# A change to a kernel

A Trainium2 kernel in raw Bass. Each change is traced through the code before it is run; then its result is given, and at the end why.

## The inputs

From the reference program:

~~~python
D_MODEL = 1024
BATCH = 1
SEQ = 512
DEPTH = 2
SSM_GROUP = 16
N_GROUPS = D_MODEL // SSM_GROUP
SSM_STATE = 64
N_HEADS = 16
HEAD_DIM = D_MODEL // N_HEADS
ATTN_DIM = N_HEADS * HEAD_DIM
D_FF = 4 * D_MODEL
Q_BLOCK = 128
N_A_LAYERS = DEPTH // 2
N_B_LAYERS = DEPTH - N_A_LAYERS
RMS_EPS = 1e-6
DT_MIN = 1e-3
DT_MAX = 1e-1
DEPTH_2 = 1
MEM_LEN = 256
DIFF_HEADS = 8
DIFF_HEAD_DIM = 64
DIFF_V_DIM = 2 * DIFF_HEAD_DIM
DIFF_QK_WIDTH = DIFF_HEADS * 2 * DIFF_HEAD_DIM
DIFF_WIDTH = DIFF_HEADS * DIFF_V_DIM
CONV_WIDTH = D_MODEL
CONV_K = 3
MEM_HEADS = 4
MEM_HEAD_DIM = 256
MEM_WIDTH = MEM_HEADS * MEM_HEAD_DIM
N_BRANCH = 3
D_FF_2 = 4 * D_MODEL
NORM_EPS = 1e-6
MASK_VALUE = -1e30
SPLIT_SIZES = (DIFF_QK_WIDTH, DIFF_QK_WIDTH, DIFF_WIDTH, 3 * CONV_WIDTH, MEM_WIDTH, N_BRANCH * D_MODEL)
SPLIT_POINTS = tuple(int(v) for v in np.cumsum(SPLIT_SIZES)[:-1])
PROJ_WIDTH = int(sum(SPLIT_SIZES))
_drawn_inputs = setup_inputs
def setup_inputs(seed=0):
    out = dict(first_inputs(seed))
    for name, value in second_inputs(seed + 1).items():
        if name != "x":
            out[name + "_2"] = value
    return out
def setup_inputs(seed=0):
    import zlib
    import numpy as np
    out = dict(_drawn_inputs(seed))
    spreads = {}
    factors = {'ssm_a_re': 64.0,
     'norm_mem_g_2': 8.0,
     'q_norm_g_2': 6.577,
     'k_norm_g_2': 6.163,
     'lam_k1_2': 2.997,
     'lam_q2_2': 24.141,
     'lam_k2_2': 64.0,
     'subln_g_2': 11.855,
     'mq_norm_g_2': 8.0,
     'mk_norm_g_2': 8.0,
     'norm_mlp_g_2': 3.802}
    for name, (base, spread) in spreads.items():
        noise = np.random.default_rng([zlib.crc32(name.encode()), seed]).standard_normal(out[name].shape)
        drawn = base * np.exp(spread * noise) if base else spread * noise
        out[name] = __import__('jax').numpy.asarray(drawn.astype(out[name].dtype))
    for name, factor in factors.items():
        out[name] = (out[name] * factor).astype(out[name].dtype)
    return out
~~~

## The kernel

This version passes the check below. Parts that the changes do not touch are left out, as marked.

~~~python
import math
from contextlib import ExitStack
import numpy as np
import concourse.bass as bass
from concourse import mybir
F32 = mybir.dt.float32
F32R = mybir.dt.float32r
ACT = mybir.ActivationFunctionType
ALU = mybir.AluOpType
AX = mybir.AxisListType
P = 128
D = 1024
L = 512
KC = D // P
TB = L // P
DFF = 4 * D
QUARTERS = DFF // D
EPS = 1e-6
G = 64
GC = 16
NS = 64
CH = P // GC
NK = L // CH
GB = 8
BATCHES = G // GB
# ... lines 26 to 30 left out
HD = 64
DH = 8
MH = 4
ML = 256
MB = ML // P
STAGES = [("glu", 16)]
for _m in ("mlp1", "mlp2", "mlp3"):
    if _m == "mlp2":
# ... lines 39 to 45 stand in the diff
for _n, _c in STAGES:
# ... lines 47 to 52 stand in the diff
PERS = [D, 256, 128]
# ... lines 54 to 56 left out
        self.at, self.idx, self.it, self.body = at, idx, it, body
    def done(self, d=0):
        n = self.at + d + 1
        return n if self.it is None else self.it * self.body + n
# ... lines 61 to 63 left out
    def chunk(self, per=1):
        n = self.idx // per
        return n if self.it is None else self.it * (self.body // per) + n
# ... lines 67 to 69 left out
    def up(self, sem, by=1):
        self.n[sem] = self.n.get(sem, 0) + by
        return self.now(sem)
    def now(self, sem, d=0):
        n = self.n.get(sem, 0) + d
        return n if self.it is None or not self.per.get(sem) else self.it * self.per[sem] + n
def loop(eng, cnt, times, per):
    before = {s: cnt.n.get(s, 0) for s in per}
# ... lines 78 to 84 left out
def slabs(eng, cnt, name, per, body=4, peel=0):
    first, count = FIRST[name], COUNT[name]
# ... lines 87 to 98 left out
def two_blocks(nc, a):
    ctx = ExitStack()
    base = 16512
    KB = 1024
    def at(name, off, shape, dt=F32):
        return nc.alloc_sbuf_tensor_at(name, [P] + list(shape), dt, offset=base + off)
    R = at("resid", 0, [KC, L])
    raw = at("w_raw", 16 * KB, [RAW, D])
    WH = at("w_hi", 32 * KB, [2, D], F32R)
    WL = at("w_lo", 40 * KB, [2, D], F32R)
    M = at("merged", 48 * KB, [KC, L])
    P1, P2, P3, P4 = (64 + 32 * i for i in range(4))
    XH, XL = at("x_hi", P1 * KB, [KC, L], F32R), at("x_lo", (P1 + 16) * KB, [KC, L], F32R)
    AH, AL = at("a_hi", P2 * KB, [KC, L], F32R), at("a_lo", (P2 + 16) * KB, [KC, L], F32R)
    QH, QL = at("q_hi", P3 * KB, [KC, L], F32R), at("q_lo", (P3 + 16) * KB, [KC, L], F32R)
    KH, KL = at("k_hi", P4 * KB, [KC, L], F32R), at("k_lo", (P4 + 16) * KB, [KC, L], F32R)
# ... lines 115 to 127 left out
    D_PL, D_PH = at("dif_pl", 53 * KB, [NE], F32R), at("dif_ph", 58 * KB, [NE], F32R)
# ... lines 129 to 139 stand in the diff
        so += nbytes
        assert so <= 192 * KB, so
        return at(name, so - nbytes, shape, dt)
    U = ss("ssm_u", G * NK * 4, [G, NK])
    V = ss("ssm_v", G * NK * 4, [G, NK])
    S = ss("ssm_s", G * NK * 4, [G, NK])
    soS = so - G * NK * 4
    Bre, Bim = (at(n, soS + i * G * GC * 4, [G, GC]) for i, n in enumerate(("b_re", "b_im")))
# ... lines 148 to 153 stand in the diff
    KP = ss("ssm_kp", 2 * GB * (2 * CH - 1) * GC * 4, [2, GB, 2 * CH - 1, GC])
# ... lines 155 to 166 left out
    so = 192 * KB
# ... lines 168 to 175 left out
    RB = sm("rms", [L])
    T, T2, SQ, ACC, PSQ = (sm(n, [L]) for n in ("t", "t2", "sq", "acc", "psq"))
    VAL = at("val", (P2 + 28) * KB, [L])
    ident = sm("ident", [P])
    onesd = sm("ones", [P])
    bo64 = sm("ones64", [P])
    bo16 = PSQ[:, 0:P]
    maskr, identr = sm("mask_r", [P], F32R), sm("ident_r", [P], F32R)
    VECT, COLT = sm("vecs", [len(VECS), KC]), sm("cols", [len(COLS)])
    vec = {n: VECT[:, i, :] for i, n in enumerate(VECS)}
    col = {n: COLT[:, i:i + 1] for i, n in enumerate(COLS)}
    lamv = at("lam_v", (P4 + 31) * KB, [4 * HD])
    mx, sums, rs = sm("mx", [2, TB]), sm("sums", [2, TB]), sm("rs", [2, TB])
    lam2, nlam, epsc = sm("lam2", [2]), sm("nlam", [1]), sm("epsc", [len(PERS) + 1])
    vec["final_mix"] = sm("final_mix", [KC])[:]
    MBUF = (T, VAL, at("val2", (P2 + 24) * KB, [L]), at("val3", (P2 + 30) * KB, [L]))
# ... lines 192 to 197 stand in the diff
        for i, n in enumerate(names.split()):
# ... lines 199 to 201 left out
    with ctx:
        LIN = [pb("lin0"), pb("lin1")]
        SCP = ctx.enter_context(nc.psum_tensor("sc", [P, 2 * 512], F32))
        SC = [SCP[:, 0:512], SCP[:, 512:1024], pb("sc2")]
        CS = [SC[0][:, 0:P], SC[2][:, 0:2 * P], SC[0][:, P:L], SC[1][:]]
        BANKS = ((3,), (2, 0), (1,))
        TRP = ctx.enter_context(nc.psum_tensor("tr", [P, 2 * 512], F32))
        TR = [TRP[:, 0:512], TRP[:, 512:1024], pb("tr2")]
        AUX = TR[2]
        MS = [SC[qb // 2][:, qb % 2 * ML:(qb % 2 + 1) * ML] for qb in range(TB)]
        MO = (SC[2], TR[2])
        XTP, YTP = (LIN[i][:].rearrange("p (j g) -> p j g", j=CH) for i in range(2))
        TW = SCP[:].rearrange("p (g j c) -> p g j c", g=GB, j=CH)
# ... lines 215 to 221 stand in the diff
        s_raw = [sem(f"raw_full{i}") for i in range(RAW)]
        s_hi, s_lo = sem("w_hi_done"), sem("w_lo_done")
        s_used, s_evac = sem("slab_used"), sem("slab_evac")
        s_x, s_hid = sem("x_ready"), sem("hid_ready")
        s_t, s_h = sem("t_ready"), sem("h_ready")
        s_step, s_astep, s_pstep = sem("dve_step"), sem("act_step"), sem("pool_step")
        s_in = [sem(f"in{i}") for i in range(7)]
        s_out = sem("out_written")
        s_ss, s_ms, s_v, s_rt = sem("sumsq_ready"), sem("meansq_ready"), sem("var_ready"), sem("root_ready")
        s_sig, s_sq, s_tp = sem("sig_ready"), sem("square_ready"), sem("transposed")
# ... lines 232 to 236 left out
        s_ph, s_pl, s_o, s_oh = sem("probs_hi"), sem("probs_lo"), sem("attn_out"), sem("attn_hi")
        s_tab, s_b0, s_cl, s_wt, s_wtt, s_wi = (sem(n) for n in ("tables_ready", "b0_ready", "cl_ready", "wt_ready", "wt_transposed", "wi_ready"))
        s_k, s_kp, s_vk, s_vr, s_yk = (sem(n) for n in ("kernels_done", "kp_ready", "inflow_done", "inflow_read", "within_done"))
        s_mt = [sem(f"mt_full{i}") for i in range(2)]
        s_u, s_usq, s_usum = (sem(n) for n in ("u_ready", "u_squares", "u_sum"))
        s_pow, s_xt, s_kd = (sem(n) for n in ("powers_ready", "power_tables", "kp_d_added"))
        s_mid, s_state, s_y2, s_z = (sem(n) for n in ("block_states_ready", "states_ready", "y2_done", "z_ready"))
# ... lines 244 to 249 stand in the diff
        block = ctx.enter_context(nc.Block())
# ... lines 251 to 258 left out
        def _(sp):
            def load(slot, slab, full):
# ... lines 261 to 275 stand in the diff
                             a["z"][h * D // ZP:(h + 1) * D // ZP].rearrange("(n p) t -> p n t", p=P)).then_inc(s_zb[h], 16)
            for h in range(ZP):
                sp.wait_ge(s_z, (h + 1) * BATCHES // ZP)
# ... lines 279 to 316 left out
        def _(pe):
# ... lines 318 to 337 left out
            def chunks(n=KC, per=1):
                x0 = c.now(s_x)
                c.up(s_x, n)
                return lambda k: x0 + per * (k + 1)
            def stage(name, xh, xl, cols=L, ready=None, norm=False, mid=None, mid_at=3):
                first = ready is not None
                second = None
                for sl in slabs(pe, c, name, {}, peel=int(first)):
                    if second is not None:
                        linear(sl, xh, xl, cols, second, None, 2)
                    else:
# ... lines 349 to 364 stand in the diff
                    last = nc.tensor.transpose(TRP[:, g * P:(g + 1) * P], WT[:, g, :, :].rearrange("p j c -> p (j c)"), ident[:])
# ... lines 366 to 381 stand in the diff
                if b:
# ... lines 383 to 386 left out
                                            CL[:, at_g, :, :].rearrange("p j c -> p (j c)"), start=True, stop=True)
# ... lines 388 to 393 stand in the diff
                last.then_inc(s_yk, 1)
            pe.wait_ge(s_b0, 2)
            def keep_clock(bank, n):
                for _ in range(n):
                    nc.tensor.matmul(bank[:], ident[:], U[:, 0:GB, :].rearrange("p g k -> p (g k)"), start=True, stop=True)
# ... lines 399 to 406 left out
                last.then_inc(s_y2, 1)
# ... lines 408 to 425 stand in the diff
            keep_clock(WB[7], 1)
# ... lines 427 to 641 left out
            def mixed(name, xh, xl):
                for sl in slabs(pe, c, name, {}, peel=1):
                    if sl.idx % 2 == 0:
                        linear(sl, XH, XL)
                    else:
                        if sl.idx == 1:
# ... lines 648 to 676 stand in the diff
                if h + 1 < MH:
# ... lines 678 to 690 left out
                for j in range(2):
                    cols = slice((2 * h + j) * P, (2 * h + j + 1) * P)
                    for kb in range(MB):
                        nc.tensor.matmul(MO[j][:], MVH[:, kb, cols], M_PH[:, kb, :], start=(kb == 0), stop=False)
# ... lines 695 to 702 stand in the diff
            c = Counts()
            def split_hi(sl):
                if sl.at + 2 >= NSLAB: return
                b, r = (sl.at + 2) % 2, (sl.at + 2) % RAW
                act.wait_ge(s_raw[r], sl.raw_full(2))
                if sl.at >= 0:
                    act.wait_ge(s_used, sl.done())
                nc.scalar.activation(WH[:, b, :], raw[:, r, :], ACT.Copy).then_inc(s_hi, 1)
            def f32(ap):
                return ap.bitcast(F32)
            def hi(dst, src, scale=1.0):
                nc.scalar.activation(dst, src, ACT.Copy, scale=scale).then_inc(s_h, 1)
# ... lines 715 to 719 left out
            def root_and_half_square(y, ms, t, per):
                root(y, ms, per)
                act.wait_ge(s_rt, c.now(s_rt))
# ... lines 723 to 734 stand in the diff
            nc.scalar.activation(SA["er"], SA["zr"], ACT.Exp).then_inc(s_astep, 1)
            act.wait_ge(s_v, c.up(s_v))
            nc.scalar.activation(SA["sin"], SA["th"], ACT.Sin).then_inc(s_astep, 1)
            nc.scalar.activation(SA["cos"], SA["ph"], ACT.Sin).then_inc(s_astep, 1)
# ... lines 739 to 745 stand in the diff
                j = slice(first, first + CH)
                nc.scalar.activation(x[top], LR[top, j, :], ACT.Copy).then_inc(s_xt, 1)
# ... lines 748 to 760 stand in the diff
                    act.wait_ge(s_vk, b - 1)
                for j in range(2):
# ... lines 763 to 773 stand in the diff
                if b >= 2:
                    act.wait_ge(s_mt[b % 2], 16 * CH * (b // 2))
                for j in range(2):
                    nc.scalar.activation(KP[0:GC, b % 2, 4 * j:4 * j + 4, CH - 1:, :].rearrange("p g j c -> p g (j c)"),
# ... lines 778 to 787 stand in the diff
                    nc.scalar.activation(Y[:, b * GB:(b + 1) * GB, :].rearrange("p g k -> p (g k)"), WB[b][:], ACT.Gelu_apprx_tanh).then_inc(s_z, 1)
                act.wait_ge(s_z, (h + 1) * BATCHES // ZP)
# ... lines 790 to 805 left out
            def row(t, n):
                return t[:, bass.ds(n, 1), :].rearrange("p a t -> p (a t)") if not isinstance(n, int) else t[:, n, :]
# ... lines 808 to 814 stand in the diff
                    n = sl.chunk(2)
                    act.wait_ge(s_used, sl.done())
# ... lines 817 to 841 left out
            def keys(name, dst, blocks=TB, behind=None):
                for sl in slabs(act, c, name, {s_tp: 4}, peel=int(behind is not None)):
                    split_hi(sl)
                    if behind is not None and sl.idx == 0:
                        behind()
                    act.wait_ge(s_tp, c.up(s_tp))
                    hi(dst[:, 0:blocks, bass.ds(sl.chunk() * P, P)], TR[0][:, 0:blocks * P].rearrange("p (b d) -> p b d", b=blocks))
# ... lines 849 to 978 left out
            def mixed(name, b):
                for sl in slabs(act, c, name, {s_mg: 2}):
                    split_hi(sl)
                    if sl.idx % 2 == 0:
                        act.wait_ge(s_evac, sl.done())
                        nc.scalar.activation(SQ[:], T[:], ACT.Sigmoid, bias=gain(b, sl.chunk(2))).then_inc(s_sig, 1)
                    else:
                        c.up(s_mg)
# ... lines 987 to 1007 stand in the diff
                for kb in range(MB):
                    nc.scalar.activation(M_PH[:, kb, :], TR[kb][:], ACT.Copy).then_inc(s_ph, 1)
                if h + 1 < MH:
                    mem_exps()
# ... lines 1012 to 1025 stand in the diff
        def _(dve):
            c = Counts()
            TT, STT, TS = nc.vector.tensor_tensor, nc.vector.scalar_tensor_tensor, nc.vector.tensor_scalar
            def after(ins):
                ins.then_inc(s_step, 1)
                dve.wait_ge(s_step, c.up(s_step))
            def f32(ap):
                return ap.bitcast(F32)
            def split_lo(sl):
                if sl.at + 2 >= NSLAB: return
                b, r = (sl.at + 2) % 2, (sl.at + 2) % RAW
                dve.wait_ge(s_hi, sl.done(2))
                TT(WL[:, b, :], raw[:, r, :], f32(WH[:, b, :]), ALU.subtract).then_inc(s_lo, 1)
            def lo(dst, src, h, ready, scale=1.0):
                dve.wait_ge(s_h, c.up(s_h))
                STT(out=dst, in0=src, scalar=scale, in1=f32(h), op0=ALU.mult, op1=ALU.subtract).then_inc(ready, 1)
                c.up(ready)
            def row(t, n):
                return t[:, bass.ds(n, 1), :].rearrange("p a t -> p (a t)") if not isinstance(n, int) else t[:, n, :]
            def gain(name, n):
                v = vec[name]
                return v[:, bass.ds(n, 1)] if not isinstance(n, int) else v[:, n:n + 1]
            def split_read():
                dve.wait_ge(s_x, c.now(s_x))
# ... lines 1050 to 1052 left out
            def refine(y, ms, t, eps):
                after(STT(out=t, in0=y, scalar=-0.5, in1=y, op0=ALU.mult, op1=ALU.mult))
                after(STT(out=t, in0=ms, scalar=eps, in1=t, op0=ALU.add, op1=ALU.mult))
                after(STT(out=y, in0=t, scalar=1.5, in1=y, op0=ALU.add, op1=ALU.mult))
# ... lines 1057 to 1092 left out
            after(TT(A_["s1"], A_["t0"], A_["t1"], ALU.add))
# ... lines 1094 to 1100 stand in the diff
                shape = [P, n, G]
# ... lines 1102 to 1236 left out
            def keys(name, rb, h, l, cols=L, blocks=TB, behind=None):
                for sl in slabs(dve, c, name, {s_h: 4, s_x: 4}, peel=int(behind is not None)):
                    dve.wait_ge(s_used, sl.done())
                    TT((T, T2)[sl.idx % 2][:, 0:cols], LIN[sl.at % 2][:, 0:cols], rb, ALU.mult).then_inc(s_evac, 1)
                    split_lo(sl)
                    if behind is not None and sl.idx == 0:
                        behind()
                    s = bass.ds(sl.chunk() * P, P)
                    lo(l[:, 0:blocks, s], TR[0][:, 0:cols].rearrange("p (b d) -> p b d", b=blocks), h[:, 0:blocks, s], s_x)
# ... lines 1246 to 1468 left out
            def mixed(name, first=False):
                per = {s_sig: 2, s_mg: 2}
                for sl in slabs(dve, c, name, per):
# ... lines 1472 to 1485 left out
                    TT(T2[:], LIN[sl.at % 2][:], SQ[:], ALU.mult).then_inc(s_evac, 1)
                    split_lo(sl)
                    dve.wait_ge(s_evac, sl.done())
# ... lines 1489 to 1500 stand in the diff
                        dve.wait_ge(s_sc, c.up(s_sc))
# ... lines 1502 to 1509 left out
            def mem_probs():
                dve.wait_ge(s_e, c.up(s_e, TB))
# ... lines 1512 to 1518 stand in the diff
                mem_gate(2 * h)
# ... lines 1520 to 1525 left out
# ... lines 1526 to 1532 stand in the diff
                dve.wait_ge(s_used, sl.done())
                dve.wait_ge(s_sig, c.up(s_sig))
                if n:
                    dve.wait_ge(s_mg, c.now(s_mg))
                TT(T2[:], LIN[sl.at % 2][:], MG[n][:], ALU.mult).then_inc(s_evac, 1)
                split_lo(sl)
                dve.wait_ge(s_evac, sl.done())
# ... lines 1540 to 1546 stand in the diff
        @block.gpsimd
        def _(pool):
            c = Counts()
            g_ = nc.gpsimd
            def after(ins):
                ins.then_inc(s_pstep, 1)
                pool.wait_ge(s_pstep, c.up(s_pstep))
# ... lines 1554 to 1575 left out
# ... lines 1576 to 1581 stand in the diff
                    return (t[:, :, b * GB:(b + 1) * GB].rearrange("p j g -> p g j").unsqueeze(3)
# ... lines 1583 to 1630 left out
def kernel(**inputs):
# ... lines 1632 to 1635 left out
    def cols(w):
        return w.reshape(KC, P, -1, P).transpose(2, 1, 0, 3).reshape(-1, P, D)
    def weave(*parts):
        return np.stack(parts, axis=1).reshape(-1, P, D)
    def mlp(w1, w2):
        up, down = cols(w1), [cols(w2[q * D:(q + 1) * D]) for q in range(QUARTERS)]
# ... lines 1642 to 1648 left out
    part = [win[i * KC:(i + 1) * KC] for i in range(10)]
    w = np.concatenate(
        [weave(glu[0:KC], glu[KC:])] + mlp(x["mlp_w1"][0], x["mlp_w2"][0])
# ... lines 1652 to 1658 stand in the diff
# ... lines 1659 to 1661 left out
    vecs = dict(mlp0=x["mlp_norm"][0], mix1=x["mix_norm"][1], kv=x["kv_norm"], mlp1=x["mlp_norm"][1],
                final=x["final_norm"], mix_2=x["norm_mix_g_2"][0], memg=x["norm_mem_g_2"][0],
                mlp_2=x["norm_mlp_g_2"][0], cw0=x["conv_w_2"][0, 0], cw1=x["conv_w_2"][0, 1], cw2=x["conv_w_2"][0, 2],
                bg0=bg[0:D], bg1=bg[D:2 * D], bg2=bg[2 * D:])
# ... lines 1666 to 1669 left out
    mq, mk = x["mq_norm_g_2"][0], x["mk_norm_g_2"][0]
# ... lines 1671 to 1681 left out
    ssm_s = np.concatenate([logdt, twice(x["ssm_a_re"][0]), twice(x["ssm_a_im"][0]), g0, skip], axis=1)
    xs = x["x"][0]
# ... lines 1684 to 1690 stand in the diff
        vecs=np.stack([feat(vecs[n]) for n in VECS], axis=1), cols=np.stack([colsd[n] for n in COLS], axis=1),
        lamv=np.broadcast_to(lamv[None, :], (P, 4 * HD)),
        mem=x["mem_2"][0].T.reshape(KC, P, ML).transpose(1, 0, 2))
# ... lines 1694 to 1699 stand in the diff
    return r.results[0]["out"].transpose(2, 1, 0).reshape(1, L, D)
~~~

## The check

Each version is built for the chip and then run in the instruction-level simulator with its race detector on. The run must end, and the outputs must be finite and agree with the reference within bounds. A version can fail by a data race, a semaphore race, a deadlock, NaN or inf, wrong values, a read of memory that it has not written, or a refusal by the build. The simulator fills memory that was never written with NaN and refuses most reads of bytes that still belong to an earlier tile.

## Change 1, to the kernel above

~~~diff
--- before.py
+++ after.py
@@ -39,7 +39,7 @@
         STAGES += [("fox_f", 1), ("fox_qkv", 24), ("fox_o", 8)]
     if _m == "mlp3":
         STAGES += [("dif_q", 8), ("dif_k", 8), ("dif_v", 8), ("conv", 24), ("dif_o", 16), ("conv_o", 16),
-                   ("mem_k", 8), ("mem_v", 8), ("mem_q", 8), ("mem_g", 8), ("mem_o", 8), ("merge_o", 8)]
+                   ("mem_q", 8), ("mem_g", 8), ("mem_o", 8), ("merge_o", 8)]
     STAGES += [(_m + ".up0", 8), (_m + ".up1", 8), (_m + ".down0", 8), (_m + ".up2", 8), (_m + ".down1", 8),
                (_m + ".up3", 8), (_m + ".down2", 8), (_m + ".down3", 8)]
 FIRST, COUNT, NSLAB = {}, dict(STAGES), 0
@@ -47,6 +47,7 @@
     FIRST[_n] = NSLAB
     NSLAB += _c
 RAW = 4
+MEM_SLABS, MEM_PAIRS, MEM_ROWS = 16, 8, 4
 VECS = ["mlp0", "mix1", "kv", "mlp1", "final", "mix_2", "memg", "mlp_2", "cw0", "cw1", "cw2", "bg0", "bg1", "bg2"]
 COLS = ["bf", "qg", "kg", "sub", "mq0", "mq1", "mk0", "mk1", "sgn"]
 E_OFF = [P * n * (n + 1) // 2 for n in range(TB)]
@@ -129,11 +130,11 @@
     CU, CY = at("conv_u", P4 * KB, [KC, L]), at("conv_y", (P4 + 16) * KB, [KC, L])
     XQ, XQG = at("x_sq", P2 * KB, [KC, L]), at("x_gain_sq", (P2 + 16) * KB, [KC, L])
     MX = at("mem_x", P2 * KB, [KC, ML])
-    MXH, MXL = at("mem_xh", (P2 + 8) * KB, [KC, ML], F32R), at("mem_xl", (P2 + 16) * KB, [KC, ML], F32R)
+    KR, VR = at("mem_k_raw", (P2 + 8) * KB, [KC, ML]), at("mem_v_raw", (P2 + 16) * KB, [MB, D])
     M_E = at("mem_e", (P2 + 8) * KB, [TB, ML])
     M_PH, M_PL = at("mem_ph", (P2 + 16) * KB, [MB, L], F32R), at("mem_pl", (P2 + 20) * KB, [MB, L], F32R)
-    MKH, MKL = at("mk_hi", P4 * KB, [KC, ML], F32R), at("mk_lo", (P4 + 8) * KB, [KC, ML], F32R)
-    MVH, MVL = at("mv_hi", (P4 + 16) * KB, [MB, D], F32R), at("mv_lo", (P4 + 24) * KB, [MB, D], F32R)
+    MKH, MKL = at("mk_hi", P3 * KB, [KC, ML], F32R), at("mk_lo", (P3 + 8) * KB, [KC, ML], F32R)
+    MVH, MVL = at("mv_hi", (P3 + 16) * KB, [MB, D], F32R), at("mv_lo", (P3 + 24) * KB, [MB, D], F32R)
     so = 48 * KB
     def ss(name, nbytes, shape, dt=F32):
         nonlocal so
@@ -148,6 +149,8 @@
     Cre, Cim, B0, DK = (at(n, i * G * GC * 4, [G, GC]) for i, n in enumerate(("c_re", "c_im", "b_0", "d_diag")))
     CL = ss("ssm_cl", G * CH * GC * 4, [G, CH, GC])
     Y = ss("ssm_y", G * NK * 4, [G, NK])
+    USQ = at("ssm_usq", so - 3 * G * NK * 4, [G, NK])
+    ME, MST = at("mem_early", so - 8 * KB, [KC, ML]), at("mem_stage", so - 16 * KB, [MEM_ROWS, 2 * ML])
     WT = at("ssm_wt", 32 * KB, [GB, CH, GC])
     WI = [at("ssm_wi0", 36 * KB, [GB, P]), at("ssm_wi1", 44 * KB, [GB, P])]
     MT = at("ssm_mt", 40 * KB, [2, GB, P])
@@ -192,6 +195,9 @@
     MG = [at(f"mem_gate{i}", (P2 + off) * KB, [L]) for i, off in enumerate((0, 2, 4, 6, 12, 14, 24, 30))]
     MRB = at("mem_rms", (P2 + 26) * KB, [ML])
     MSQ = at("mem_sq", (P2 + 27) * KB, [ML])
+    MT2, KACC = at("mem_t", P2 * KB, [ML]), at("mem_acc", (P2 + 1) * KB, [ML])
+    KSQ = at("mem_k_sq", (P2 + 2) * KB, [2 * ML])
+    KEYR, KEYT = at("key_rms", (P2 + 28) * KB, [MB]), at("key_t", (P2 + 28) * KB + 32, [MB])
     SA = {}
     for tile, names in ((T2, "logdt are aim gain skip dt er zr"), (SQ, "th ph sin cos n den"),
                         (ACC, "t0 t1 wr wi s1 s2 s3 num"), (T, "w_si_r w_si_i skip_g rms_a root")):
@@ -215,7 +221,9 @@
         for i, n in enumerate("fr fi var rms".split()):
             SA[n] = SC[2][:, i * G:(i + 1) * G]
         TBA = SCP[:].rearrange("p (g c) -> p g c", c=GC)
-        IN = (SC[2], TR[2])
+        IN = SC[2]
+        KEYM = TR[1][:, 0:MB * HD].rearrange("p (b c) -> p b c", b=MB)[:, :, 0]
+        MB_OF = [TR[0], TR[1], TR[0], TR[2], TR[2], SC[2], TR[2], SC[1]]
         WB = (LIN[0], LIN[1], TR[0], TR[1], SC[2], TR[2], SC[0], SC[1])
         def sem(name):
             return ctx.enter_context(nc.semaphore(name))
@@ -244,6 +252,12 @@
         s_zd, s_zb = ([sem(f"{n}{i}") for i in range(ZP)] for n in ("z_dram", "zb_full"))
         s_mg = sem("merged_ready")
         s_memin = sem("mem_in")
+        s_cols, s_me, s_mex = sem("cols_in"), sem("mem_early_in"), sem("mem_scaled")
+        s_mw = [sem(f"mem_w{i}") for i in range(RAW)]
+        s_mu, s_mread, s_mst, s_kvr = sem("mem_slab_used"), sem("mem_pair_read"), sem("mem_stored"), sem("mem_kv_raw_in")
+        s_keym, s_keyr, s_krt, s_kt, s_ksq, s_km, s_kroot, s_kn, s_khi, s_vhi, s_mkv = (sem(n) for n in (
+            "key_means", "key_root", "key_rms_ready", "mem_k_scaled", "mem_k_squared", "mem_k_means", "mem_k_root",
+            "mem_k_normed", "mem_k_hi", "mem_v_hi", "mem_kv_ready"))
         s_xq, s_xsum, s_xcomb = sem("x_squared"), sem("x_sums_ready"), sem("x_sums_combined")
         s_gfm, s_rnorm = sem("final_mix_ready"), sem("resid_normed")
         maskf = RB[:, 0:P]
@@ -261,15 +275,38 @@
                 sp.dma_start(raw[:, slot, :], a["w"][bass.ds(slab, 1), :, :].rearrange("a p n -> (a p) n")).then_inc(full, 16)
             sp.wait_ge(s_in[0], 16)
             sp.dma_start(U[:], a["x_a"]).then_inc(s_in[6], 16)
+            sp.dma_start(ME[:], a["mem"]).then_inc(s_me, 16)
             sp.wait_ge(s_in[5], 48)
-            for s in range(RAW):
+            def mem_load(i):
+                if i >= RAW:
+                    sp.wait_ge(s_mu, i - RAW + 1)
+                sp.dma_start(raw[:, i % RAW, :], a["w_mem"][i]).then_inc(s_mw[i % RAW], 16)
+            def mem_store(p):
+                sp.wait_ge(s_mread, p + 1)
+                sp.dma_start(a["kv"][p], MST[:, p % MEM_ROWS, :]).then_inc(s_mst, 16)
+            def weights(s):
+                sp.wait_ge(s_mu, MEM_SLABS - RAW + s + 1)
                 load(s, s, s_raw[s])
+            for i in range(RAW):
+                mem_load(i)
+            for p in range(MEM_PAIRS - 3):
+                for i in range(2):
+                    mem_load(RAW + 2 * p + i)
+                mem_store(p)
             for b in range(BATCHES):
+                if b == 4:
+                    for i in range(2):
+                        mem_load(MEM_SLABS - 2 + i)
+                    mem_store(MEM_PAIRS - 3)
                 sp.wait_ge(s_kd, b + 1)
                 if b >= 2:
                     sp.wait_ge(s_yk, b - 1)
                 for j in range(CH):
                     toeplitz_rows(sp, b, j)
+            for p in range(2):
+                mem_store(MEM_PAIRS - 2 + p)
+                for i in range(2):
+                    weights(2 * p + i)
             def z_load(h):
                 sp.wait_ge(s_zd[h], 16 * CH)
                 sp.dma_start(ZB[:, h * KC // ZP:(h + 1) * KC // ZP, :],
@@ -349,16 +386,44 @@
                         linear(sl, xh, xl, cols, mid if first else None, ready if first else None, mid_at)
                     second = mean_square if first and norm else None
                     first = False
+            mem_at = [0]
+            def memory(n):
+                for i in range(mem_at[0], mem_at[0] + n):
+                    slab, k = divmod(i, KC)
+                    pair, half = divmod(slab, 2)
+                    bank = MB_OF[pair]
+                    if k == 0:
+                        pe.wait_ge(s_mw[slab % RAW], 16 * (slab // RAW + 1))
+                        if half == 0 and bank in MB_OF[:pair]:
+                            pe.wait_ge(s_mread, pair)
+                    if slab < MEM_SLABS // 2:
+                        last = nc.tensor.matmul(bank[:, half * ML:(half + 1) * ML], raw[:, slab % RAW, k * P:(k + 1) * P], ME[:, k, :],
+                                                start=(k == 0), stop=(k == KC - 1))
+                    else:
+                        for j in range(2 * k, 2 * k + 2):
+                            mb, ch = divmod(j, KC)
+                            o = mb * ML + half * P
+                            last = nc.tensor.matmul(bank[:, o:o + P], ME[:, ch, mb * P:(mb + 1) * P], raw[:, slab % RAW, ch * P:(ch + 1) * P],
+                                                    start=(ch == 0), stop=(ch == KC - 1))
+                    if k == KC - 1:
+                        last.then_inc(s_mu, 1)
+                mem_at[0] += n
             pe.wait_ge(s_const, 1)
             for h in range(2):
                 pe.wait_ge(s_usq, h + 1)
                 for b in range(h * BATCHES // 2, (h + 1) * BATCHES // 2):
-                    last = nc.tensor.matmul(AUX[:], bo16, Y[:, b * GB:(b + 1) * GB, :].rearrange("p g k -> p (g k)"),
+                    last = nc.tensor.matmul(AUX[:], bo16, USQ[:, b * GB:(b + 1) * GB, :].rearrange("p g k -> p (g k)"),
                                             start=(b == 0), stop=(b == BATCHES - 1))
             last.then_inc(s_usum, 1)
+            pe.wait_ge(s_mex, KC)
+            memory(48)
+            pe.wait_ge(s_v, 3)
+            memory(16)
             pe.wait_ge(s_u, 1)
             def transposes(b):
                 pe.wait_ge(s_wt, b + 1)
+                if b == 0:
+                    pe.wait_ge(s_mread, 3)
                 if b:
                     pe.wait_ge(s_wi, 2 * b)
                 for g in range(GB):
@@ -366,16 +431,18 @@
                 last.then_inc(s_wtt, 1)
             def inflow(b):
                 pe.wait_ge(s_wi, 2 * (b + 1))
-                if b >= 2:
-                    pe.wait_ge(s_vr, b - 1)
+                if b:
+                    pe.wait_ge(s_vr, b)
                 for g in range(GB):
-                    last = nc.tensor.matmul(IN[b % 2][:, g * NK:(g + 1) * NK], WI[b % 2][:, g, :], U[:, b * GB + g, :],
+                    last = nc.tensor.matmul(IN[:, g * NK:(g + 1) * NK], WI[b % 2][:, g, :], U[:, b * GB + g, :],
                                             start=True, stop=True)
                 last.then_inc(s_vk, 1)
             transposes(0)
             for b in range(1, BATCHES):
                 transposes(b)
+                memory(2)
                 inflow(b - 1)
+            memory(2)
             inflow(BATCHES - 1)
             def kernels(b):
                 pe.wait_ge(s_cl, b + 1)
@@ -388,6 +455,8 @@
                 last.then_inc(s_k, 1)
             def within(b):
                 pe.wait_ge(s_mt[b % 2], 16 * CH * (b // 2 + 1))
+                if WB[b] in MB_OF:
+                    pe.wait_ge(s_mread, max(p for p in range(MEM_PAIRS) if MB_OF[p] is WB[b]) + 1)
                 for g in range(GB):
                     last = nc.tensor.matmul(WB[b][:, g * NK:(g + 1) * NK], MT[:, b % 2, g, :], U[:, b * GB + g, :],
                                             start=(g == 0), stop=False)
@@ -408,18 +477,19 @@
             kernels(0)
             kernels(1)
             pe.wait_ge(s_vr, BATCHES)
-            keep_clock(WB[5], 4)
-            for b in range(BATCHES - 2):
+            memory(8)
+            for b, n in enumerate((4, 4, 5, 5, 6, 0)):
                 kernels(b + 2)
-                if b:
-                    keep_clock(WB[5], 1)
+                memory(n)
                 within(b)
             pe.wait_ge(s_kp, 2 * BATCHES)
+            memory(6)
             pe.wait_ge(s_mid, 1)
-            keep_clock(WB[7], 5)
+            memory(10)
             for b in range(2):
                 outflow(b)
             within(6)
+            pe.wait_ge(s_mread, MEM_PAIRS)
             keep_clock(WB[7], 4)
             for b in range(2, 6):
                 outflow(b)
@@ -648,29 +718,43 @@
                             pe.wait_ge(s_x, c.now(s_x))
                         linear(sl, xh, xl)
             mixed("dif_o", QH, QL)
-            c.up(s_x, KC)
             mean_square(ML)
-            mixed("conv_o", KH, KL)
+            for mb in range(MB):
+                last = nc.tensor.matmul(TR[1][:, mb * HD:(mb + 1) * HD], ACC[:, mb * P:(mb + 1) * P], onesd[:, 0:HD],
+                                        start=(mb == 0), stop=(mb == MB - 1))
+            last.then_inc(s_keym, 1)
+            def key_means():
+                pe.wait_ge(s_ksq, c.up(s_ksq))
+                for j in range(2):
+                    last = nc.tensor.matmul(AUX[:, 0:ML], onesd[:], KSQ[:, j * ML:(j + 1) * ML], start=(j == 0), stop=(j == 1))
+                last.then_inc(s_km, 1)
+            def conv_out():
+                for sl in slabs(pe, c, "conv_o", {s_ksq: 1}):
+                    if sl.idx % 2 == 0:
+                        linear(sl, XH, XL, mid=key_means if sl.idx % 4 == 2 else None)
+                    else:
+                        if sl.idx == 1:
+                            pe.wait_ge(s_x, c.now(s_x))
+                        linear(sl, KH, KL)
+            conv_out()
             def mem_scores(h):
                 for qb in range(TB):
                     q = slice(qb * P, (qb + 1) * P)
                     for j in range(2):
                         ch = 2 * h + j
-                        nc.tensor.matmul(MS[qb], QH[:, ch, q], MKH[:, ch, :], start=(j == 0), stop=False)
-                        nc.tensor.matmul(MS[qb], QH[:, ch, q], MKL[:, ch, :], start=False, stop=False)
-                        last = nc.tensor.matmul(MS[qb], QL[:, ch, q], MKH[:, ch, :], start=False, stop=(j == 1))
+                        nc.tensor.matmul(MS[qb], KH[:, ch, q], MKH[:, ch, :], start=(j == 0), stop=False)
+                        nc.tensor.matmul(MS[qb], KH[:, ch, q], MKL[:, ch, :], start=False, stop=False)
+                        last = nc.tensor.matmul(MS[qb], KL[:, ch, q], MKH[:, ch, :], start=False, stop=(j == 1))
                     if qb % 2:
                         last.then_inc(s_sc, 1)
             def mem_gate(i, mid=None):
                 linear(Slab(FIRST["mem_g"] + i, i, None, 0), XH, XL, mid=mid)
-            tail = head_norm("mem_k", onesd, MXH, MXL, ML, 2)
-            c.up(s_x, KC)
-            tail = to_keys("mem_v", MXH, MXL, ML, MB, first=tail)
             mem_x0 = c.now(s_x)
             def first_mem_scores():
                 pe.wait_ge(s_x, mem_x0 + 2)
+                pe.wait_ge(s_mkv, 4 * MH)
                 mem_scores(0)
-            tail = head_norm("mem_q", onesd, XH, XL, L, 2, first=tail, before_last=first_mem_scores)
+            tail = head_norm("mem_q", onesd, XH, XL, L, 2, before_last=first_mem_scores)
             for h in range(MH):
                 mem_gate(2 * h, tail if h == 0 else None)
                 pe.wait_ge(s_e, c.up(s_e, TB))
@@ -695,8 +779,8 @@
                         nc.tensor.matmul(MO[j][:], MVH[:, kb, cols], M_PL[:, kb, :], start=False, stop=False)
                         last = nc.tensor.matmul(MO[j][:], MVL[:, kb, cols], M_PH[:, kb, :], start=False, stop=(kb == MB - 1))
                     last.then_inc(s_o, 1)
-            stage("mem_o", QH, QL, ready=chunks())
-            stage("merge_o", KH, KL, ready=chunks())
+            stage("mem_o", KH, KL, ready=chunks())
+            stage("merge_o", QH, QL, ready=chunks())
             mlp("mlp3")
         @block.scalar
         def _(act):
@@ -723,12 +807,12 @@
                 nc.scalar.activation(t, y, ACT.Square, scale=0.5 ** 0.5).then_inc(s_rt, 1)
                 c.up(s_rt)
             act.dma_start(T2[:, 0:5 * G], a["ssm_s"]).then_inc(s_in[0], 16)
+            act.dma_start(COLT[:], a["cols"]).then_inc(s_cols, 16)
             for dst, name in ((Bre, "b_re"), (Bim, "b_im"), (GR, "gain_r")):
                 act.dma_start(dst[:], a[name]).then_inc(s_in[5], 16)
+            act.dma_start(VECT[:], a["vecs"]).then_inc(s_in[2], 16)
             for dst, name in ((Cre, "c_re"), (Cim, "c_im")):
                 act.dma_start(dst[:], a[name]).then_inc(s_in[4], 16)
-            act.dma_start(VECT[:], a["vecs"]).then_inc(s_in[2], 16)
-            act.dma_start(COLT[:], a["cols"]).then_inc(s_in[2], 16)
             act.wait_ge(s_in[0], 16)
             nc.scalar.activation(SA["dt"], SA["logdt"], ACT.Exp).then_inc(s_astep, 1)
             act.wait_ge(s_v, c.up(s_v))
@@ -739,7 +823,16 @@
             act.wait_ge(s_in[6], 16)
             for h in range(2):
                 g = slice(h * G // 2, (h + 1) * G // 2)
-                nc.scalar.activation(Y[:, g, :], U[:, g, :], ACT.Square).then_inc(s_usq, 1)
+                nc.scalar.activation(USQ[:, g, :], U[:, g, :], ACT.Square).then_inc(s_usq, 1)
+            act.wait_ge(s_in[2], 16)
+            act.wait_ge(s_me, 16)
+            for k in range(KC):
+                nc.scalar.activation(ME[:, k, :], ME[:, k, :], ACT.Copy, scale=vec["memg"][:, k:k + 1]).then_inc(s_mex, 1)
+            def mem_read(p):
+                act.wait_ge(s_mu, 2 * (p + 1))
+                if p >= MEM_ROWS:
+                    act.wait_ge(s_mst, 16 * (p - MEM_ROWS + 1))
+                nc.scalar.activation(MST[:, p % MEM_ROWS, :], MB_OF[p][:], ACT.Copy).then_inc(s_mread, 1)
             top, bot = slice(0, NS), slice(NS, P)
             act.wait_ge(s_pow, 1)
             for first, x, y in ((0, XT, YT), (1, XTP, YTP)):
@@ -748,13 +841,17 @@
                 nc.scalar.activation(x[bot], LI[bot, j, :], ACT.Copy).then_inc(s_xt, 1)
                 nc.scalar.activation(y[top], LI[top, j, :], ACT.Copy, scale=-1.0).then_inc(s_xt, 1)
                 nc.scalar.activation(y[bot], LR[bot, j, :], ACT.Copy).then_inc(s_xt, 1)
+            mem_read(0)
             root(SA["rms_a"], SA["var"], D, s_v)
             act.wait_ge(s_rt, c.now(s_rt))
             nc.scalar.activation(SA["rms"], SA["rms_a"], ACT.Copy).then_inc(s_rt, 1)
             c.up(s_rt)
+            mem_read(1)
             act.wait_ge(s_tab, 1)
             for half, src in ((slice(0, NS), BBr), (slice(NS, P), BBi)):
                 nc.scalar.activation(B0[half], src[half], ACT.Copy).then_inc(s_b0, 1)
+            mem_read(2)
+            mem_read(3)
             def inflow_weights(b):
                 act.wait_ge(s_wtt, b + 1)
                 if b >= 2:
@@ -763,11 +860,12 @@
                     nc.scalar.activation(WI[b % 2][:, 4 * j:4 * j + 4, :].rearrange("p g n -> p (g n)"), TR[j][:], ACT.Copy).then_inc(s_wi, 1)
             def inflow_read(b):
                 act.wait_ge(s_vk, b + 1)
-                nc.scalar.activation(V[:, b * GB:(b + 1) * GB, :].rearrange("p g k -> p (g k)"), IN[b % 2][:], ACT.Copy).then_inc(s_vr, 1)
+                nc.scalar.activation(V[:, b * GB:(b + 1) * GB, :].rearrange("p g k -> p (g k)"), IN[:], ACT.Copy).then_inc(s_vr, 1)
             inflow_weights(0)
             for b in range(1, BATCHES):
                 inflow_weights(b)
                 inflow_read(b - 1)
+            mem_read(4)
             inflow_read(BATCHES - 1)
             def kernels(b):
                 act.wait_ge(s_k, b + 1)
@@ -778,10 +876,14 @@
                                          SC[j][0:GC, :].rearrange("p (g n) -> p g n", g=4), ACT.Copy).then_inc(s_kp, 1)
             for b in range(BATCHES):
                 kernels(b)
+                if b in (3, 6):
+                    mem_read(5 + b // 6)
             act.wait_ge(s_kd, BATCHES)
             for i in range(2):
                 act.wait_ge(s_mt[i], 16 * CH * BATCHES // 2)
             act.dma_start(R[:], a["x_b"]).then_inc(s_in[1], 16)
+            mem_read(MEM_PAIRS - 1)
+            act.wait_ge(s_mst, 16 * MEM_PAIRS)
             def gelus(h):
                 for b in range(h * BATCHES // ZP, (h + 1) * BATCHES // ZP):
                     act.wait_ge(s_y2, b + 1)
@@ -808,7 +910,6 @@
             def gain(name, n):
                 v = vec[name]
                 return v[:, bass.ds(n, 1)] if not isinstance(n, int) else v[:, n:n + 1]
-            act.wait_ge(s_in[2], 32)
             for sl in slabs(act, c, "glu", {s_t: 2}, peel=1):
                 split_hi(sl)
                 if sl.idx % 2:
@@ -987,21 +1088,46 @@
             act.wait_ge(s_evac, FIRST["conv"] + COUNT["conv"])
             act.wait_ge(s_o, c.now(s_o))
             act.dma_start(MX[:], a["mem"]).then_inc(s_memin, 16)
+            for h in range(MH):
+                act.dma_start(KR[:, 2 * h:2 * h + 2, :].rearrange("p j m -> p (j m)"), a["kv"][h]).then_inc(s_kvr, 16)
+                act.dma_start(VR[:, :, 2 * h * P:2 * (h + 1) * P], a["kv"][MH + h].rearrange("p (b d) -> p b d", b=MB)).then_inc(s_kvr, 16)
             mixed("dif_o", "bg0")
-            act.wait_ge(s_memin, 16)
-            for n in range(KC):
-                hi(MXH[:, n, :], MX[:, n, :], vec["memg"][:, n:n + 1])
             root(MRB[:], AUX[:, 0:ML])
-            mixed("conv_o", "bg1")
-            head_norm("mem_k", MKH, MBUF, ML, 2, 2 * P)
-            keys("mem_v", MVH, MB)
+            act.wait_ge(s_keym, 1)
+            nc.scalar.activation(KEYR[:], KEYM, ACT.Abs_reciprocal_sqrt, bias=epsc[:, 0:1]).then_inc(s_keyr, 1)
+            def heads(t, n):
+                return t[:, bass.ds(n * 2, 2), :].rearrange("p j m -> p (j m)") if not isinstance(n, int) else t[:, 2 * n:2 * n + 2, :].rearrange("p j m -> p (j m)")
+            def conv_out():
+                act.wait_ge(s_krt, 1)
+                for sl in slabs(act, c, "conv_o", {s_mg: 2, s_kt: 1, s_km: 1, s_kn: 1}):
+                    split_hi(sl)
+                    h = sl.chunk(4)
+                    if sl.idx % 2 == 0:
+                        act.wait_ge(s_evac, sl.done())
+                        nc.scalar.activation(SQ[:], T[:], ACT.Sigmoid, bias=gain("bg1", sl.chunk(2))).then_inc(s_sig, 1)
+                    else:
+                        c.up(s_mg)
+                    if sl.idx % 4 == 0:
+                        act.wait_ge(s_kt, c.up(s_kt))
+                        nc.scalar.activation(KSQ[:], heads(KR, h), ACT.Square).then_inc(s_ksq, 1)
+                    if sl.idx % 4 == 1:
+                        for mb in range(MB):
+                            v = bass.ds(h * 2 * P, 2 * P) if not isinstance(h, int) else slice(2 * h * P, 2 * (h + 1) * P)
+                            nc.scalar.activation(MVH[:, mb, v], VR[:, mb, v], ACT.Copy, scale=KEYR[:, mb:mb + 1]).then_inc(s_vhi, 1)
+                    if sl.idx % 4 == 2:
+                        act.wait_ge(s_km, c.up(s_km))
+                        nc.scalar.activation(KACC[:], AUX[:, 0:ML], ACT.Abs_reciprocal_sqrt, bias=epsc[:, 1:2]).then_inc(s_kroot, 1)
+                    if sl.idx % 4 == 3:
+                        act.wait_ge(s_kn, c.up(s_kn))
+                        nc.scalar.activation(heads(MKH, h), heads(KR, h), ACT.Copy).then_inc(s_khi, 1)
+            conv_out()
             def mem_exps():
                 for qb in range(TB):
                     if qb % 2 == 0:
                         act.wait_ge(s_mx, c.up(s_mx))
                     nc.scalar.activation(M_E[:, qb, :], MS[qb], ACT.Exp,
                                          bias=mx[:, 0, qb:qb + 1], accum_out=sums[:, 0, qb:qb + 1]).then_inc(s_e, 1)
-            head_norm("mem_q", QH, MBUF, L, 2, 2 * P, mem_exps)
+            head_norm("mem_q", KH, MBUF, L, 2, 2 * P, mem_exps)
             for h in range(MH):
                 split_hi(Slab(FIRST["mem_g"] + 2 * h, 2 * h, None, 0))
                 act.wait_ge(s_tp, c.up(s_tp))
@@ -1012,14 +1138,14 @@
                 split_hi(Slab(FIRST["mem_g"] + 2 * h + 1, 2 * h + 1, None, 0))
                 for j in range(2):
                     act.wait_ge(s_o, c.up(s_o))
-                    nc.scalar.activation(QH[:, 2 * h + j, :], MO[j][:], ACT.Copy).then_inc(s_oh, 1)
+                    nc.scalar.activation(KH[:, 2 * h + j, :], MO[j][:], ACT.Copy).then_inc(s_oh, 1)
             act.wait_ge(s_evac, FIRST["mem_g"] + COUNT["mem_g"])
             for n in range(KC):
                 nc.scalar.activation(MG[n][:], MG[n][:], ACT.Sigmoid, bias=gain("bg2", n)).then_inc(s_sig, 1)
             for n in range(KC):
                 split_hi(Slab(FIRST["mem_o"] + n, n, None, 0))
                 act.wait_ge(s_mg, c.up(s_mg))
-                hi(KH[:, n, :], M[:, n, :])
+                hi(QH[:, n, :], M[:, n, :])
             residual_hi("merge_o", "mlp_2")
             mlp("mlp3", ())
         @block.vector
@@ -1094,7 +1220,7 @@
             after(TT(A_["t0"], LI[:, 1, :], A_["are"], ALU.mult))
             after(TT(A_["t1"], A_["num"], A_["aim"], ALU.mult))
             after(TT(A_["s2"], A_["t0"], A_["t1"], ALU.subtract))
-            dve.wait_ge(s_in[2], 32)
+            dve.wait_ge(s_cols, 16)
             after(STT(out=A_["fr"], in0=A_["s1"], scalar=col["sgn"], in1=A_["den"], op0=ALU.mult, op1=ALU.mult))
             after(STT(out=A_["fi"], in0=A_["s2"], scalar=col["sgn"], in1=A_["den"], op0=ALU.mult, op1=ALU.mult))
             for n in (1, 2, 4):
@@ -1489,12 +1615,49 @@
                     TT(row(M, n), row(M, n), T2[:], ALU.add).then_inc(s_mg, 1)
                     c.up(s_mg)
             mixed("dif_o", first=True)
-            for n in range(KC):
-                lo(MXL[:, n, :], MX[:, n, :], MXH[:, n, :], s_x, gain("memg", n))
             inv_rms(MRB[:], AUX[:, 0:ML], ML)
-            mixed("conv_o")
-            head_norm("mem_k", MRB[:], ["mk0", "mk1"], MKH, MKL, MBUF, ML, 2, 2 * P)
-            keys("mem_v", MRB[:], MVH, MVL, ML, MB)
+            dve.wait_ge(s_keyr, 1)
+            refine(KEYR[:], KEYM, KEYT[:], EPS)
+            dve.sem_inc(s_krt, 1)
+            dve.wait_ge(s_kvr, 16 * 2 * MH)
+            def heads(t, n):
+                return t[:, bass.ds(n * 2, 2), :] if not isinstance(n, int) else t[:, 2 * n:2 * n + 2, :]
+            def conv_out():
+                for sl in slabs(dve, c, "conv_o", {s_sig: 2, s_mg: 2, s_kroot: 1, s_khi: 1, s_vhi: 2, s_step: 3}):
+                    dve.wait_ge(s_used, sl.done())
+                    h, n = sl.chunk(4), sl.chunk(2)
+                    if sl.idx % 2 == 0:
+                        split_read()
+                        TT(T[:], LIN[sl.at % 2][:], RB[:], ALU.mult).then_inc(s_evac, 1)
+                    else:
+                        dve.wait_ge(s_sig, c.up(s_sig))
+                        TT(T2[:], LIN[sl.at % 2][:], SQ[:], ALU.mult).then_inc(s_evac, 1)
+                    split_lo(sl)
+                    if sl.idx % 2:
+                        dve.wait_ge(s_evac, sl.done())
+                        TT(row(M, n), row(M, n), T2[:], ALU.add).then_inc(s_mg, 1)
+                        c.up(s_mg)
+                    if sl.idx % 4 == 0:
+                        TT(heads(KR, h), heads(KR, h), MRB[:].unsqueeze(1).to_broadcast([P, 2, ML]), ALU.mult).then_inc(s_kt, 1)
+                    if sl.idx % 4 == 1:
+                        for mb in range(MB):
+                            v = bass.ds(h * 2 * P, 2 * P) if not isinstance(h, int) else slice(2 * h * P, 2 * (h + 1) * P)
+                            dve.wait_ge(s_vhi, c.up(s_vhi))
+                            STT(out=MVL[:, mb, v], in0=VR[:, mb, v], scalar=KEYR[:, mb:mb + 1], in1=f32(MVH[:, mb, v]),
+                                op0=ALU.mult, op1=ALU.subtract).then_inc(s_mkv, 1)
+                    if sl.idx % 4 == 2:
+                        dve.wait_ge(s_kroot, c.up(s_kroot))
+                        after(STT(out=MT2[:], in0=KACC[:], scalar=0.5, in1=KACC[:], op0=ALU.mult, op1=ALU.mult))
+                        after(STT(out=MT2[:], in0=AUX[:, 0:ML], scalar=EPS * 2 * P / D, in1=MT2[:], op0=ALU.add, op1=ALU.mult))
+                        after(STT(out=KACC[:], in0=MT2[:], scalar=-1.5, in1=KACC[:], op0=ALU.add, op1=ALU.mult))
+                        for j in range(2):
+                            k = KR[:, bass.ds(h * 2 + j, 1), :].rearrange("p a m -> p (a m)") if not isinstance(h, int) else KR[:, 2 * h + j, :]
+                            i = STT(out=k, in0=k, scalar=col[f"mk{j}"], in1=KACC[:], op0=ALU.mult, op1=ALU.mult)
+                        i.then_inc(s_kn, 1)
+                    if sl.idx % 4 == 3:
+                        dve.wait_ge(s_khi, c.up(s_khi))
+                        TT(heads(MKL, h), heads(KR, h), f32(heads(MKH, h)), ALU.subtract).then_inc(s_mkv, 2)
+            conv_out()
             def mem_max():
                 for qb in range(TB):
                     if qb % 2 == 0:
@@ -1512,7 +1675,7 @@
                 after(nc.vector.reciprocal(rs[:, 0, :], sums[:, 0, :]))
                 for qb in range(TB):
                     TS(M_E[:, qb, :], M_E[:, qb, :], rs[:, 0, qb:qb + 1], None, ALU.mult).then_inc(s_p, 1)
-            head_norm("mem_q", RB[:], ["mq0", "mq1"], QH, QL, MBUF, L, 2, 2 * P, mem_max, mem_probs)
+            head_norm("mem_q", RB[:], ["mq0", "mq1"], KH, KL, MBUF, L, 2, 2 * P, mem_max, mem_probs)
             for h in range(MH):
                 if h:
                     mem_probs()
@@ -1526,7 +1689,7 @@
                 mem_gate(2 * h + 1)
                 for j in range(2):
                     dve.wait_ge(s_oh, c.up(s_oh))
-                    TT(QL[:, 2 * h + j, :], MO[j][:], f32(QH[:, 2 * h + j, :]), ALU.subtract).then_inc(s_x, 1)
+                    TT(KL[:, 2 * h + j, :], MO[j][:], f32(KH[:, 2 * h + j, :]), ALU.subtract).then_inc(s_x, 1)
                     c.up(s_x)
             for n in range(KC):
                 sl = Slab(FIRST["mem_o"] + n, n, None, 0)
@@ -1540,7 +1703,7 @@
                 TT(M[:, n, :], M[:, n, :], T2[:], ALU.add).then_inc(s_mg, 1)
                 c.up(s_mg)
                 norm_resid(n)
-                lo(KL[:, n, :], M[:, n, :], KH[:, n, :], s_x)
+                lo(QL[:, n, :], M[:, n, :], QH[:, n, :], s_x)
             dve.wait_ge(s_rnorm, KC)
             residual("merge_o", "mlp_2")
             mlp("mlp3", ())
@@ -1576,6 +1739,7 @@
             pool.sem_inc(s_const, 1)
             after(g_.memset(KP[0:GC, :, :, :, :], 0.0))
             pool.wait_ge(s_in[4], 32)
+            pool.wait_ge(s_usum, 1)
             pool.wait_ge(s_xt, 4)
             for b in range(BATCHES):
                 def tab(t):
@@ -1652,7 +1816,7 @@
         + [cols(forget), weave(cols(x["attn_wq"][0]), cols(kvf[:, 0:D]), cols(kvf[:, D:2 * D])), cols(x["attn_wo"][0])]
         + mlp(x["mlp_w1"][1], x["mlp_w2"][1])
         + [part[0], part[1], part[2], weave(part[3], part[5], part[4]), weave(part[7], cols(x["w_attn_o_2"][0])),
-           weave(part[8], cols(x["w_conv_o_2"][0])), cols(x["w_mem_kv_2"][0]), part[6],
+           weave(part[8], cols(x["w_conv_o_2"][0])), part[6],
            part[9], cols(x["w_mem_o_2"][0]), cols(x["w_o_2"][0])]
         + mlp(x["w_mlp_in_2"][0], x["w_mlp_out_2"][0]))
     assert w.shape[0] == NSLAB
@@ -1684,7 +1848,7 @@
     x_a = xs.reshape(SB, SI, CH, G, GC)[:, :, ::-1].transpose(2, 4, 3, 1, 0).reshape(P, G, NK)
     lamv = np.concatenate([x[n][0] for n in ("lam_q1_2", "lam_k1_2", "lam_q2_2", "lam_k2_2")])
     arrays = dict(
-        w=w, x_a=x_a, x_b=xs.T.reshape(KC, P, L).transpose(1, 0, 2), ssm_s=ssm_s,
+        w=w, w_mem=cols(x["w_mem_kv_2"][0]), x_a=x_a, x_b=xs.T.reshape(KC, P, L).transpose(1, 0, 2), ssm_s=ssm_s,
         gain_r=np.broadcast_to(x["mix_norm"][0].reshape(1, G, GC), (P, G, GC)),
         b_re=twice(x["ssm_b_re"][0]), b_im=twice(x["ssm_b_im"][0]),
         c_re=twice(x["ssm_c_re"][0].transpose(0, 2, 1)), c_im=twice(x["ssm_c_im"][0].transpose(0, 2, 1)),
@@ -1694,6 +1858,7 @@
     arrays = {n: np.ascontiguousarray(v) for n, v in arrays.items()}
     aps = {n: nc.dram_tensor(n, v.shape, F32, kind="ExternalInput").ap() for n, v in arrays.items()}
     aps["z"] = nc.dram_tensor("z_scratch", (D, L), F32, kind="Internal").ap()
+    aps["kv"] = nc.dram_tensor("kv_scratch", (MEM_PAIRS, P, 2 * ML), F32, kind="Internal").ap()
     aps["out"] = nc.dram_tensor("out", (P, KC, L), F32, kind="ExternalOutput").ap()
     two_blocks(nc, aps)
     r = run_bass_kernel_spmd(nc, [arrays], core_ids=[0])
~~~

### Trace

1. Hunks in diff order.
   - STAGES drops `mem_k` and `mem_v`, 16 slabs.
   - `MEM_SLABS, MEM_PAIRS, MEM_ROWS = 16, 8, 4` is added.
   - KR and VR replace MXH and MXL; MKH to MVL move from P4 to P3.
   - USQ, ME and MST overlay the CL/Y space; MT2, KACC, KSQ, KEYR and KEYT overlay P2.
   - IN becomes SC[2] alone; MB_OF gives each pair a PSUM bank.
   - New semaphores include `s_mw[4]`, `s_mu`, `s_mread`, `s_mst` and `s_kvr`.
   - SP gains `mem_load`, `mem_store` and `weights`.
   - PE gains `memory(n)`, changed inflow waits, the key means and `conv_out`.
   - ACT gains the `ME` scaling, `mem_read(0..7)`, the KR/VR loads and `conv_out`.
   - DVE waits on `s_cols`, refines KEYR and gains `conv_out`.
   - Pool waits on `s_usum`. The host adds `w_mem` and `kv_scratch`.

2. Overlay bytes. G*NK*4 = 16384. Y is [so-16K, so) and CL is the 32 KiB below it, so USQ at so-48K is CL's first half. ME is 8*256*4 = 8 KiB, Y's upper half. MST is 4*512*4 = 8 KiB, Y's lower half. Can Pool write CL over USQ before PE has read it? `pool.wait_ge(s_usum, 1)` follows PE's last USQ matmul and precedes the printed table loop. Can a GELU write Y too soon? ACT first waits `s_mu` 16 inside `mem_read(7)`, so ME is consumed, then `s_mst` 128, the full total of eight stores. Both close.

3. Steps of `memory`. The total is 16*8 = 128. The calls give 48+16 = 64, then 7*2+2 = 16 for 80, then 8 for 88, then 4+4+5+5+6+0 = 24 for 112, then 6 and 10 for 128. For K slabs, `raw` is [in, out] and ME is [in, mem], giving [out, mem]. For V slabs, j runs 0..15 with mb = j//8, so each group of eight chunks finishes before the next start. A later start in the same bank clears flags, not finished data. The Trainium skill's PSUM page says exactly that.

4. PSUM banks, pairs 0..7: TR0, TR1, TR0, TR2, TR2, SC2, TR2, SC1. Pair 2 waits `s_mread` 2, pair 4 waits 4, pair 6 waits 6. Pair 3 in TR2 follows `pe.wait_ge(s_v, 3)`, the third ACT-visible `s_v`, the variance made from AUX. `transposes(0)` waits `s_mread` 3. Pair 5 in SC2 follows `s_vr` 8. Pair 7 in SC1 follows `s_kp` 16. `within(2)` waits 3, `within(4)` 6, `within(5)` 7, and `keep_clock(WB[7], 4)` follows 8. No bank overlap appears.

5. Is there a cycle between SP, PE and ACT? The SP prologue loads 0..13. Load 13 needs `s_mu` 10, reached at step 80, before the last inflow. `mem_store(4)` needs `mem_read(4)`, which comes after `inflow_weights(7)`. At b = 4, loads 14 and 15 need `s_mu` 11 and 12; PE reaches step 96 before `within(1)`. `mem_store(5)` needs `mem_read(5)`, after `kernels(3)`, which needs only Toeplitz block 1. `mem_read(6)` needs `s_mu` 14, reached at step 112 before `within(4)`; PE then takes `kernels(7)` and `within(5)`. `mem_read(7)` needs `s_mu` 16, after `s_mid`. `weights(s)` waits 13+s, so slot s has finished slab 12+s. No cycle.

6. Loads into `raw`: each slot has its own `s_mw[i % RAW]`, and load i waits `s_mu` i-3, so two loads on one semaphore are never in flight together. PE's wait of 16*(slab//4+1) has one meaning. Closed.

7. Stores out of MST, by contrast, share one semaphore. SP runs `sp.dma_start(a["kv"][p], MST[:, p % MEM_ROWS, :]).then_inc(s_mst, 16)` after `sp.wait_ge(s_mread, p + 1)` only. ACT runs `if p >= MEM_ROWS: act.wait_ge(s_mst, 16 * (p - MEM_ROWS + 1))` and then overwrites row p % 4. For p = 4 the wait is 16 and is meant to say that store 0 has read row 0.
   Can store 1 be in flight then? Between `mem_store(0)` and `mem_store(1)` SP issues loads 6 and 7, with waits on `s_mu` 3 and 4. Nothing waits on `s_mst`. ACT does `mem_read(0..3)` without an `s_mst` wait, so several stores may be outstanding together.

8. Does issue on one queue order their completions? The Trainium skill's DMA page says completion is not FIFO per issuing engine. It says that two DMAs in flight sharing one semaphore can meet a wait of 16 with a mixture of partial increments, and prescribes one semaphore per in-flight slot. So if both are in flight, 16 can be made of, say, 10 from store 0 and 6 from store 1, while six engines still owe store 0 data. The same holds for p = 5, 6, 7 with waits 32, 48, 64. Is store 0 ordered another way? `s_mu` counts PE matmuls and `s_mread` counts ACT copies; neither follows a store. The final wait of 128 is a full total, but comes after these four. This stays open as a fault.

9. Does the kernel's other printed DMA counting share this shape? `s_mt` is split by parity, block b+2 being held by `s_yk`; `s_in[5]` is waited at its total 48; `s_zd` and `s_zb` are per part. Those counts are unambiguous; `s_mst` is not.

10. Vector and column loads: VECT alone is on `s_in[2]` (16) and ACT waits 16; COLT is on `s_cols` and DVE waits 16. Both are totals.

11. The later part. `s_kvr` is waited at 128 = 8*16, a total, and ACT's VR read follows `s_kt` from DVE after it. `kv` is written before ACT passed `s_mst` 128 and is loaded by ACT afterwards. What else lives at P2+8..24 KiB at that moment is in left-out lines; the printed wait on `s_o` precedes the loads.

12. `conv_out`, four trips. ACT squares at slab 0 into KSQ, PE averages inside slab 2, ACT roots at slab 2, DVE normalises and ACT takes the high half at slab 3. AUX is rewritten only after the next `s_ksq`, which follows the next `s_kt`, after DVE's AUX read. Per-trip counts agree: `s_vhi` 2, `s_step` 3, `s_kn` 1. `s_mkv` gains 2+2 per trip, 16 in all, equal to `4 * MH`. `.then_inc(s_mkv, 2)` is an unusual amount: the skill's overview gives compute increments as 1. Whether the builder refuses 2 is not shown.

13. Moves between P3 and P4. MKH and MVH are written after `dif_o` has used QH/QL, ordered by `s_used`. The `mem_q` result goes to KH/KL after `conv_o`. QH is written again from M only after the attention's `s_o`. The removed `c.up(s_x, KC)` matches the removed `lo` calls, and `s_h` drops by the same 8 on both sides.

14. Weighing. Banks, counts and deadlock close; the increment by 2 is a minor doubt. The fault met first is `mem_read(4)`: its wait for 16 on `s_mst` can be met by increments of different stores in flight together. The overwritten row would be a data race as a consequence, but the ambiguous wait itself comes first. The forecast is a semaphore race, with a pass if the simulator holds one queue's stores to be in order.

Verdict before the run: it fails with a semaphore race (chance of passing: 27 in 100).

### Result

The version passed the check.

## Why change 1 passed

A near version failed with a data race:

~~~text
RaceCondition: Single-core race (core 0)
READ(mem_t_163) without proper synchronization with prior op WRITE(mem_t_163) which is DVE instruction #1558, but this READ is only synchronized with DVE instructions through #1556.
Prior Instruction I-16908 : DVE TensorScalarPtr wait:S[mem_k_root]>=R[DVE_tmp_16905] out=[dt.float32@mem_t_163_set:[[256, 128], [1, 256]]] in=[dt.float32@mem_acc_164_set:[[256, 128], [1, 256]], 0.5, dt.float32@mem_acc_164_set:[[256, 128], [1, 256]]] op0=AluOpType.mult reverse0=False op1=AluOpType.mult reverse1=False apply_transpose=False is_tensor_scalar_addr=False is_scalar_tensor_tensor=True is_tensor_tensor_scan=False negate_second_output=False  update:S[dve_step]++1
[cut]
~~~

From that version to this one:

~~~diff
--- before.py
+++ after.py
@@ -1100,5 +1100,5 @@
             def conv_out():
                 act.wait_ge(s_krt, 1)
-                for sl in slabs(act, c, "conv_o", {s_kt: 1, s_km: 1, s_kn: 1}):
+                for sl in slabs(act, c, "conv_o", {s_mg: 2, s_kt: 1, s_km: 1, s_kn: 1}):
                     split_hi(sl)
                     h = sl.chunk(4)
@@ -1106,4 +1106,6 @@
                         act.wait_ge(s_evac, sl.done())
                         nc.scalar.activation(SQ[:], T[:], ACT.Sigmoid, bias=gain("bg1", sl.chunk(2))).then_inc(s_sig, 1)
+                    else:
+                        c.up(s_mg)
                     if sl.idx % 4 == 0:
                         act.wait_ge(s_kt, c.up(s_kt))
@@ -1622,5 +1624,5 @@
                 return t[:, bass.ds(n * 2, 2), :] if not isinstance(n, int) else t[:, 2 * n:2 * n + 2, :]
             def conv_out():
-                for sl in slabs(dve, c, "conv_o", {s_sig: 2, s_mg: 2, s_kroot: 1, s_khi: 1, s_vhi: 2}):
+                for sl in slabs(dve, c, "conv_o", {s_sig: 2, s_mg: 2, s_kroot: 1, s_khi: 1, s_vhi: 2, s_step: 3}):
                     dve.wait_ge(s_used, sl.done())
                     h, n = sl.chunk(4), sl.chunk(2)
~~~

The easiest break is the rolled `conv_out` loop: 16 slabs with `body=4`, four trips. A trip's wait target comes from `self.it * self.per[sem] + n`, and only when the semaphore has an entry in `per`; otherwise `now` returns the bare `n`.

At `sl.idx % 4 == 2` DVE issues three `after(STT(...))`, each adding 1 to `s_step`. The line that keeps them right is `{s_sig: 2, s_mg: 2, s_kroot: 1, s_khi: 1, s_vhi: 2, s_step: 3}`.

The near version had the same dictionary without `s_step: 3`; it also lacked ACT's count of `s_mg`, which this message does not name. Its targets stayed at the first trip's values, already met on later trips. The message fits: the prior write is the first STT (`0.5`, `mult`, `mult`) into `mem_t`, DVE instruction #1558, and the read is synchronised only through #1556. The reader, likely the second STT taking `MT2` as `in1`, had no effective wait. The rule has two sources: the counting comes from the code, and the Trainium skill's Vector page says the pipeline drain does not make a same-engine read after write safe.

The run does not settle the chip for `s_mst`. Stores share it and ACT waits on 16, 32, 48 and 64. The simulator raised nothing, while the DMA page warns that mixed increments can meet such waits. Still, `mem_read(p)` also waits for `s_mu` 2*(p+1), so load 2p+1, which SP issued after store p-4, has completed. If both transfers use all 16 engines, the DMA page has store p-4 finished reading its row by then. Harm there: not run.

The trace in hindsight. Steps 7 and 8 decided the forecast: `act.wait_ge(s_mst, 16 * (p - MEM_ROWS + 1))` was taken as a fault the check would report. The DMA page supports the mixed count for stores in flight together, but it was assumed without evidence that stores 0 and 1 were still in flight at `mem_read(4)`. Step 8's "neither follows a store" is also wrong for `s_mu`: PE's matmuls wait for loads that SP queued behind the stores, which orders the stores' reads if every transfer uses all 16 engines. Step 14 named a related exception, one queue's stores held in order, and still ranked it second. The passing version has this sharing, and the pass alone does not settle what the chip does with it. Step 13's 8 for `s_h` is too small: it leaves out at least the eight `hi` calls of the removed `keys("mem_v", MVH, MB)`.

Step 12 listed "`s_step` 3" among agreeing counts, and three `after` calls do agree with it, but it never worked out what the entry does in `now`. Multiplying trip number by entry would have shown the riskiest line. It also left `s_mg: 2` and the `c.up(s_mg)` on ACT uncounted: 2 per trip, 8 over the loop, as on DVE. The builder doubt over `.then_inc(s_mkv, 2)` was unfounded; the build accepted it.

To carry over. When a change puts waits on a semaphore inside a rolled loop with targets from `c.up` or `c.now`, count its increments per trip and check that the loop's `per` dictionary carries that number on the engine that waits. A shared DMA semaphore waited on below its total, with transfers on it in flight together, needs another order behind the wait, as `s_mu` gives here.
